# A change to a kernel

A Trainium2 kernel in raw Bass. Each change is traced through the code before it is run; then its result is given, and at the end why.

## The inputs

From the reference program:

~~~python
D_MODEL = 1024
BATCH = 1
SEQ = 1024
DEPTH = 1
GRID_W = 64
CTX_LEN = 256
D_SSD = D_MODEL
SSD_HEADDIM = 64
SSD_HEADS = D_SSD // SSD_HEADDIM
SSD_GROUPS = 4
SSD_HEADS_PER_GROUP = SSD_HEADS // SSD_GROUPS
SSD_STATE = 128
CONV_W = 5
CHUNK = 128
CONV_DIM = D_SSD + 2 * SSD_GROUPS * SSD_STATE
D_FOURIER = D_MODEL // 2
FOURIER_GROUPS = 4
FOURIER_CH = D_FOURIER // FOURIER_GROUPS
D_MIX = D_SSD + D_FOURIER
D_PROJ = D_SSD + CONV_DIM + 2 * SSD_HEADS + D_FOURIER
N_EXPERT_GROUPS = 4
EXPERTS_PER_GROUP = 8
N_EXPERTS = N_EXPERT_GROUPS * EXPERTS_PER_GROUP
TOP_K_INNER = 2
D_EXPERT = D_MODEL // 2
EXPERT_BLOCK = 128
EPS = 1e-6
SSM_WIDTH = D_MODEL // 2
SSM_GROUP_CH = 16
SSM_GROUPS = SSM_WIDTH // SSM_GROUP_CH
SSM_STATE = 64
SGU_WIDTH = D_MODEL // 2
SGU_HEADS = 8
SGU_HEAD_DIM = SGU_WIDTH // SGU_HEADS
SGU_CHUNK = 128
IN_WIDTH = SSM_WIDTH + 2 * SGU_WIDTH
N_GROUPS = 4
N_EXPERTS_2 = N_GROUPS * EXPERTS_PER_GROUP
TOP_K = 2
D_FF_EXPERT = D_MODEL // 2
def setup_inputs(seed=0):
    out = dict(first_inputs(seed))
    for name, value in second_inputs(seed + 1).items():
        if name != "x":
            out[name + "_2"] = value
    return out
def setup_inputs(seed=0):
    import zlib
    import numpy as np
    out = dict(_drawn_inputs(seed))
    spreads = {}
    factors = {}
    for name, (base, spread) in spreads.items():
        noise = np.random.default_rng([zlib.crc32(name.encode()), seed]).standard_normal(out[name].shape)
        drawn = base * np.exp(spread * noise) if base else spread * noise
        out[name] = jnp.asarray(drawn.astype(out[name].dtype))
    for name, factor in factors.items():
        out[name] = (out[name] * factor).astype(out[name].dtype)
    return out
~~~

## The kernel

This version passes the check below. Parts that the changes do not touch are left out, as marked.

~~~python
import math
from contextlib import ExitStack
import concourse.bass as bass
from concourse import mybir
P = 128
D = 1024
SEQ = 1024
T = SEQ // P
J = D // P
N_EXPERTS = 32
SB = 64
PAIR = P + SB
NPAIR = 32
EPS = 1e-6
# ... lines 15 to 21 stand in the diff
I32 = mybir.dt.int32
# ... lines 23 to 26 left out
def bc(ap, n, axis):
    wide = ap.unsqueeze(axis)
# ... lines 29 to 31 left out
def moe_phase(nc, tag, x_in, mod, norm_w, w_rg, b_rg, w_re, b_re, w_gate, w_up, w_down, yrows, pool_dma, keep):
    xr_dram = nc.dram_tensor(f"{tag}_xr", (SEQ, D), F32, kind="Internal").ap()
    blk_dram = nc.dram_tensor(f"{tag}_blk", (1, 4 * NPAIR), I32, kind="Internal").ap()
    x_t = x_in.rearrange("(t p) d -> t p d", p=P)
    xr_t = xr_dram.rearrange("(t p) d -> t p d", p=P)
    NE, NG = w_gate.shape[0], w_re.shape[0]
# ... lines 38 to 44 stand in the diff
            return ctx.enter_context(nc.sbuf_tensor(f"{tag}_{name}", shape, dt))
        def sem(name):
            return ctx.enter_context(nc.semaphore(f"{tag}_{name}"))
        def kept(name, shape, dt=F32):
            return keep.enter_context(nc.sbuf_tensor(f"{tag}_{name}", shape, dt))
        X, ident = kept("X", [P, T, D]), kept("ident", [P, P])
        gate1, gate2, ss, rstd = (kept(n, [P, T]) for n in ("gate1", "gate2", "ss", "rstd"))
        pos1, pos2 = kept("pos1", [P, T], I32), kept("pos2", [P, T], I32)
        NB = NPAIR + 2
# ... lines 54 to 70 stand in the diff
            def sb2(name, shape, dt=F32):
                return c2.enter_context(nc.sbuf_tensor(f"{tag}_{name}", shape, dt))
            def ps2(name, shape, dt=F32):
                return c2.enter_context(nc.psum_tensor(f"{tag}_{name}", shape, dt))
# ... lines 75 to 85 left out
            SU = sb2("SU", [P, P])
            ones = sb2("ones", [P, P])
            iota_e = sb2("iota_e", [P, NE])
            iota_p = sb2("iota_p", [P, 1])
            tokf = sb2("tokf", [P, T])
            iota_s = sb2("iota_s", [P, NHI])
# ... lines 92 to 120 left out
            half, npair, over, gain = (sb2(n, [P, 1]) for n in ("half", "npair", "over", "gain"))
# ... lines 122 to 124 left out
            posf = sb2("posf", [P, T])
# ... lines 126 to 132 stand in the diff
            ps_l = ps2("ps_l", [P, T, 64])
# ... lines 134 to 139 stand in the diff
            s_sh = sem("sh")
# ... lines 141 to 146 left out
            s_xs = sem("xs")
# ... lines 148 to 153 left out
            s_M = sem("M")
# ... lines 155 to 161 stand in the diff
                @block.sync
                def _(sp):
                    for t in range(T):
                        sp.dma_start(X[:, t, :], x_t[t]).then_inc(s_x[t], 16)
                        if t == 0:
                            sp.dma_start(srow[:, :], mod[4 * D:5 * D].partition_broadcast(P)).then_inc(s_par, 16)
                            sp.dma_start(nrow[:, :], norm_w.partition_broadcast(P)).then_inc(s_par, 16)
                        if t == 1:
                            sp.dma_start(shrow[:, :], mod[3 * D:4 * D].partition_broadcast(P)).then_inc(s_sh, 16)
# ... lines 171 to 174 left out
                    sp.dma_start(br[:, NG:NG + NE], b_re.rearrange("g e -> (g e)").partition_broadcast(P)).then_inc(s_br, 16)
# ... lines 176 to 184 stand in the diff
                def _(pool):
                    nc.gpsimd.iota(iota_e[:, :], [[1, NE]], base=0, channel_multiplier=0,
                                   allow_small_or_imprecise_dtypes=True).then_inc(s_const, 1)
                    nc.gpsimd.iota(iota_p[:, :], [[0, 1]], base=0, channel_multiplier=1,
# ... lines 189 to 197 left out
                    nc.gpsimd.memset(ones[:, :], 1.0).then_inc(s_const, 1)
                    pool.wait_ge(s_const, 7)
                    nc.gpsimd.affine_select(out=SU[:, :], in_=ones[:, :], compare_op=ALU.is_gt, fill=0.0, base=0,
                                            pattern=[[1, P]], channel_multiplier=-1).then_inc(s_const, 1)
                    nc.gpsimd.affine_select(out=ident[:, :], in_=ones[:, :], compare_op=ALU.is_equal, fill=0.0,
                                            base=0, pattern=[[1, P]], channel_multiplier=-1).then_inc(s_const, 1)
# ... lines 204 to 214 stand in the diff
                                                 bounds_check=SEQ - 1, oob_is_err=False).then_inc(s_xb[0], 16)
                    nc.gpsimd.indirect_dma_start(x_b[:, :], None, xr_half,
                                                 bass.IndirectOffsetOnAxis(ap=idx_b[:, 0:1], axis=0),
                                                 bounds_check=2 * SEQ - 1, oob_is_err=False).then_inc(s_xb[1], 16)
# ... lines 219 to 250 left out
                def _(pe):
# ... lines 252 to 287 left out
                    pe.wait_ge(s_step, 2)
                    busy(12)
                    pe.wait_ge(s_step, 3)
                    busy(24)
                    for k in range(2):
                        b = [dict(start=(k == 0 and t == 0), stop=(k == 1 and t == T - 1)) for t in range(T)]
                        pe.wait_ge(s_pos, k + 1)
                        for t in range(T):
                            blocks = oh[:, k, t, :].rearrange("p (i c) -> p c i", c=3)
# ... lines 297 to 302 stand in the diff
                    def link(ins):
                        n[0] += 1
                        ins.then_inc(s_d, 1)
                        v.wait_ge(s_d, n[0])
# ... lines 307 to 433 left out
                    nc.vector.tensor_scalar(idx_a[:, :], ps_f[:, 0, :], float(PAD), None, ALU.add).then_inc(s_fi, 1)
                    nc.vector.tensor_scalar(idx_b[:, :], ps_f[:, 1, :], 2.0, upper[:, 0:1], ALU.mult, ALU.add).then_inc(s_fi, 1)
# ... lines 436 to 438 left out
                    link(nc.vector.tensor_reduce(idf[:, 3:4], early[:, :], AX.X, ALU.add))
                    link(nc.vector.tensor_tensor(isbig[:, :], iota_p[:, :], n_big, ALU.is_lt))
                    link(nc.vector.tensor_tensor(idf[:, 0:1], idf[:, 0:1], idf[:, 3:4], ALU.subtract))
                    link(nc.vector.scalar_tensor_tensor(out=idf[:, 0:1], in0=idf[:, 0:1], scalar=isbig[:, 0:1], in1=idf[:, 3:4],
                                                        op0=ALU.mult, op1=ALU.add))
# ... lines 444 to 455 stand in the diff
    blk_dram = nc.dram_tensor(f"{tag}_blk", (1, 4 * NPAIR), I32, kind="Internal").ap()
    out_t = x_out.rearrange("(t p) d -> t p d", p=P)
    xr_t = xr_dram.rearrange("(t p) d -> t p d", p=P)
    NE, NG = w_gate.shape[0], w_re.shape[0]
# ... lines 460 to 466 stand in the diff
            return ctx.enter_context(nc.sbuf_tensor(f"{tag}_{name}", shape, dt))
        def sem(name):
            return ctx.enter_context(nc.semaphore(f"{tag}_{name}"))
        X = sb("X", [P, T, D])
        ident = sb("ident", [P, P])
        NB = NPAIR + 2
        NHI = NB * PAIR // SB
# ... lines 474 to 479 stand in the diff
        with ExitStack() as products_only:
            mixed, mixed_bytes = alloc(products_only, tag)
# ... lines 482 to 495 stand in the diff
            size = [4 * (D + D // 2 + 12 * WF)]
            def sb2(name, shape, dt=F32):
                size[0] += 4 * math.prod(shape[1:])
                return c2.enter_context(nc.sbuf_tensor(f"{tag}_{name}", shape, dt))
            def ps2(name, shape, dt=F32):
                return c2.enter_context(nc.psum_tensor(f"{tag}_{name}", shape, dt))
# ... lines 502 to 506 left out
            nbig, nsml, thr, bend, send, bst, sst, sbase, bbase, early = (
# ... lines 508 to 514 stand in the diff
            xs = sb2("xs", [P, RXS, D])
# ... lines 516 to 521 left out
            SU, ones = sb2("SU", [P, P]), sb2("ones", [P, P])
            iota_e, iota_p = sb2("iota_e", [P, NE]), sb2("iota_p", [P, 1])
            tokf, iota_s = sb2("tokf", [P, T]), sb2("iota_s", [P, NHI])
            at_a, at_b = sb2("at_a", [P, NB]), sb2("at_b", [P, NB])
# ... lines 526 to 531 left out
            acc = ps2("acc", [P, 2, D])
            ps_t = ps2("ps_t", [P, J, P])
# ... lines 534 to 544 stand in the diff
                nc, tag, c2, sem, mixed, xs, X, acc, s_mm, s_y, s_x)
            with nc.Block() as block:
                @block.sync
                def _(sp):
                    mix_load(sp)
                    sp.dma_start(srow[:, :], mod[4 * D:5 * D].partition_broadcast(P)).then_inc(s_par, 16)
                    sp.dma_start(nrow, norm_w.partition_broadcast(P)).then_inc(s_par, 16)
                    sp.dma_start(shrow[:, :], mod[3 * D:4 * D].partition_broadcast(P)).then_inc(s_sh, 16)
# ... lines 553 to 559 left out
                    mix_residual(sp, T - 1)
# ... lines 561 to 575 stand in the diff
                def _(pool):
                    nc.gpsimd.iota(iota_e[:, :], [[1, NE]], base=0, channel_multiplier=0,
                                   allow_small_or_imprecise_dtypes=True).then_inc(s_const, 1)
                    nc.gpsimd.iota(iota_p[:, :], [[0, 1]], base=0, channel_multiplier=1,
# ... lines 580 to 588 left out
                    nc.gpsimd.memset(ones[:, :], 1.0).then_inc(s_const, 1)
                    pool.wait_ge(s_const, 7)
                    nc.gpsimd.affine_select(out=SU[:, :], in_=ones[:, :], compare_op=ALU.is_gt, fill=0.0, base=0,
                                            pattern=[[1, P]], channel_multiplier=-1).then_inc(s_const, 1)
                    nc.gpsimd.affine_select(out=ident[:, :], in_=ones[:, :], compare_op=ALU.is_equal, fill=0.0,
                                            base=0, pattern=[[1, P]], channel_multiplier=-1).then_inc(s_const, 1)
# ... lines 595 to 606 stand in the diff
                                                 bounds_check=SEQ - 1, oob_is_err=False).then_inc(s_xb[0], 16)
                    nc.gpsimd.indirect_dma_start(x_b[:, :], None, xr_half,
                                                 bass.IndirectOffsetOnAxis(ap=idx_b[:, 0:1], axis=0),
                                                 bounds_check=2 * SEQ - 1, oob_is_err=False).then_inc(s_xb[1], 16)
# ... lines 611 to 638 left out
                def _(pe):
# ... lines 640 to 642 left out
                    def turn(u):
# ... lines 644 to 682 left out
                    pe.wait_ge(s_step, 1)
                    busy(12)
                    pe.wait_ge(s_step, 2)
                    busy(24)
                    for k in range(2):
                        b = [dict(start=(k == 0 and t == 0), stop=(k == 1 and t == T - 1)) for t in range(T)]
                        pe.wait_ge(s_pos, k + 1)
                        for t in range(T):
                            blocks = oh[:, k, t, :].rearrange("p (i c) -> p c i", c=3)
# ... lines 692 to 697 stand in the diff
                    def link(ins):
                        n[0] += 1
                        ins.then_inc(s_d, 1)
                        v.wait_ge(s_d, n[0])
# ... lines 702 to 832 left out
                    nc.vector.tensor_scalar(idx_a[:, :], ps_f[:, 0, :], float(PAD), None, ALU.add).then_inc(s_fi, 1)
                    nc.vector.tensor_scalar(idx_b[:, :], ps_f[:, 1, :], 2.0, upper[:, 0:1], ALU.mult, ALU.add).then_inc(s_fi, 1)
# ... lines 835 to 838 left out
                    link(nc.vector.tensor_tensor(isbig[:, :], iota_p[:, :], n_big, ALU.is_lt))
                    link(nc.vector.tensor_tensor(idf[:, 0:1], idf[:, 0:1], idf[:, 3:4], ALU.subtract))
                    link(nc.vector.scalar_tensor_tensor(out=idf[:, 0:1], in0=idf[:, 0:1], scalar=isbig[:, 0:1], in1=idf[:, 3:4],
                                                        op0=ALU.mult, op1=ALU.add))
# ... lines 843 to 854 stand in the diff
    def alloc(to, tag):
        wh, wl = (to.enter_context(nc.sbuf_tensor(f"{tag}_{n}", [P, K, D], F32R)) for n in ("wh", "wl"))
        mh, ml = (to.enter_context(nc.sbuf_tensor(f"{tag}_{n}", [P, K, SEQ], F32R)) for n in ("mh", "ml"))
        grow = to.enter_context(nc.sbuf_tensor(f"{tag}_grow", [P, D], F32))
        return (wh, wl, mh, ml, grow), 4 * (2 * K * D + 2 * K * SEQ + D)
    def programs(nc, tag, ctx, sem, mixed, ring, X, acc, s_mm, s_y, s_x):
# ... lines 861 to 885 left out
        def step(t, k):
# ... lines 887 to 893 left out
        def first(pe):
# ... lines 895 to 916 left out
def moe_tail(nc, tag, sem, X, x_a, ident, ss, rstd, gate1, gate2, pos1, pos2, yrows, s_ga, final_w, out_t):
    NF = D // 2
    with ExitStack() as c2:
        def sb2(name, shape, dt=F32):
            return c2.enter_context(nc.sbuf_tensor(f"{tag}_{name}", shape, dt))
# ... lines 922 to 927 left out
        acc = c2.enter_context(nc.psum_tensor(f"{tag}_cacc", [P, 4, D], F32))
        s_mm = sem("cmm")
        s_row = sem("row")
# ... lines 931 to 938 left out
        with nc.Block() as block:
# ... lines 940 to 951 left out
                def link(ins):
                    n[0] += 1
                    ins.then_inc(s_v, 1)
                    v.wait_ge(s_v, n[0])
# ... lines 956 to 997 left out
            def _(sp):
                sp.dma_start(frow[:, :], final_w.partition_broadcast(P)).then_inc(s_row, 16)
                for t in range(T):
# ... lines 1001 to 1007 stand in the diff
    assert WF == JF // 2 * D and D == 2 * NF
    with ExitStack() as ctx:
        def sb(name, shape, dt=F32):
            return ctx.enter_context(nc.sbuf_tensor(f"{tag}_{name}", shape, dt))
        def ps(name, shape):
            return ctx.enter_context(nc.psum_tensor(f"{tag}_{name}", shape, F32))
# ... lines 1014 to 1019 stand in the diff
        hT_ah, hT_al = sb("hTah", [P, JF, P], F32R), sb("hTal", [P, JF, P], F32R)
        ring_h, ring_l = sb("ringh", [P, 2, WF], F32R), sb("ringl", [P, 2, WF], F32R)
        y_a, y_b = sb("yra", [P, D]), sb("yrb", [P, NF])
        g2a, g2b = sb("g2a", [P, D]), sb("g2b", [P, NF])
        ps_x = ps("ps_x", [P, J, P])
        ps_ga, ps_ua = ps("ps_ga", [P, NF]), ps("ps_ua", [P, NF])
        ps_b = ps("ps_b", [P, 2, HF])
# ... lines 1027 to 1033 stand in the diff
        s_wh, s_wl, s_ring, s_xTh, s_hTl = (sem(k) for k in ("wh", "wl", "ring", "xTh", "hTl"))
        s_ya, s_yb, s_one, s_g2 = (sem(k) for k in ("yca", "ycb", "one", "g2"))
        y_half = yrows.rearrange("s (h d) -> (s h) d", h=2)
        def pairs(eng):
            return eng.value_load(blk_dram[0:1, 2:3], min_val=2, max_val=NPAIR)
        with nc.Block() as block:
            @block.sync
            def _(sp):
                n = pairs(sp)
# ... lines 1043 to 1075 stand in the diff
                def scatter(i, idx, row, dst, y, s_y, r, rows):
                    pool.wait_ge(s_y, i + 2)
                    pool.sem_inc(s_one, 1)
                    nc.gpsimd.tensor_copy(row[:, :], idx[:, bass.ds(i, 1)]).then_inc(s_to[r], 1)
                    pool.wait_ge(s_to[r], i + 1)
# ... lines 1081 to 1096 stand in the diff
                def rows_a(turn):
                    pe.wait_ge(s_xb[0], 16 * turn + 16)
                    pe.wait_ge(s_xTb, turn)
                    for j in range(J):
                        last = nc.tensor.transpose(ps_x[:, j, :], x_a[:, j::J], ident[:, :])
                    last.then_inc(s_xta, 1)
                def rows_b(turn):
                    pe.wait_ge(s_xb[1], 16 * turn + 16)
                    pe.sem_inc(s_one, 1)
# ... lines 1106 to 1162 left out
                with pe.Fori(0, n) as i:
# ... lines 1164 to 1188 left out
                        down_b(i, h)
# ... lines 1190 to 1196 stand in the diff
                act.sem_inc(s_sila, 1)
                def high(p, h):
                    nc.scalar.activation(ring_h[:, h, :], w_a[p][:, h * WF:(h + 1) * WF], ACT.Copy).then_inc(s_wh, 1)
# ... lines 1200 to 1205 stand in the diff
                        act.wait_ge(s_ring, 6 * i + h + 1)
# ... lines 1207 to 1209 left out
                    act.wait_ge(s_wa[2], 16 * i + 16)
# ... lines 1211 to 1216 left out
                    act.wait_ge(s_wa[0], 16 * i + 32)
                    act.wait_ge(s_ring, 6 * i + 5)
                    high(0, 0)
                    act.wait_ge(s_ring, 6 * i + 6)
# ... lines 1221 to 1227 stand in the diff
                    v.wait_ge(s_xt, turn + 2)
                    nc.vector.tensor_copy(xT[:, :, :], ps).then_inc(s_xT, 1)
                def wide_T(turn):
                    v.wait_ge(s_xta, turn + 2)
                    nc.vector.tensor_copy(xT_ah[:, :, :], ps_x[:, :, :]).then_inc(s_xTh, 1)
                    v.wait_ge(s_xTh, turn + 1)
                    nc.vector.tensor_tensor(xT_al[:, :, :], ps_x[:, :, :], xT_ah[:, :, :].bitcast(F32), ALU.subtract).then_inc(s_xTa, 1)
                def low(p, h, q):
# ... lines 1236 to 1246 stand in the diff
                    low(2, 0, 6 * i + 4)
# ... lines 1248 to 1259 left out
                    wide_T(i + 1)
# ... lines 1261 to 1271 stand in the diff
class Chain:
# ... lines 1273 to 1279 left out
def mod_phase(nc, rows, w, b, out):
# ... lines 1281 to 1283 left out
    with ExitStack() as ctx:
        cs = ctx.enter_context(nc.sbuf_tensor("mod_c", [P, n_r, J], F32))
        sg = ctx.enter_context(nc.sbuf_tensor("mod_s", [P, n_r, J], F32))
        row = ctx.enter_context(nc.sbuf_tensor("mod_r", [P, G3, 512], F32))
        ring = ctx.enter_context(nc.sbuf_tensor("mod_ring", [P, R, NQ4, 512], F32))
        acc = ctx.enter_context(nc.psum_tensor("mod_acc", [P, G3, 512], F32))
        s_w = [ctx.enter_context(nc.semaphore(f"mod_w{r}")) for r in range(R)]
        s_c, s_b, s_silu, s_mm, s_row, s_out = (ctx.enter_context(nc.semaphore(f"mod_{k}"))
# ... lines 1292 to 1333 left out
def mod_tiles(nc, ctx, parts, acc):
# ... lines 1335 to 1340 left out
    row = ctx.enter_context(nc.sbuf_tensor("mt_row", [P, NG, 512], F32))
    ring = ctx.enter_context(nc.sbuf_tensor("mt_ring", [P, R, NQ4, 512], F32))
    s_w = [ctx.enter_context(nc.semaphore(f"mt_w{r}")) for r in range(R)]
    s_c, s_b, s_mm, s_row, s_out = (ctx.enter_context(nc.semaphore(f"mt_{k}"))
# ... lines 1345 to 1395 left out
    src, w, b, out = part
    R, NA, MC = ring.shape[1], macc.shape[1], ring.shape[2]
    n_c, n = w.shape[1] // MC, MC // NQ4
    s_w = [ctx.enter_context(nc.semaphore(f"{tag}_w{r}")) for r in range(R)]
# ... lines 1400 to 1468 left out
    order = [(0, 0), (1, 0), (0, 1), (0, 2), (1, 1), (1, 2)]
# ... lines 1470 to 1476 left out
        def sb(name, shape, dt_=F32):
            return ctx.enter_context(nc.sbuf_tensor(f"xp_{name}", shape, dt_))
        def sem(name):
            return ctx.enter_context(nc.semaphore(f"xp_{name}"))
# ... lines 1481 to 1484 left out
        rows = sb("rows", [NROW, P])
# ... lines 1486 to 1498 left out
        first = [min(J * NMC, s) for s in (0, 5, 10, 15, 20, 24, 28, 32)]
# ... lines 1500 to 1514 left out
        acc = ctx.enter_context(nc.psum_tensor("xp_acc", [P, 4, 512], F32))
# ... lines 1516 to 1518 left out
        s_to = [sem(f"to{r}") for r in range(4)]
        s_o = [sem(f"o{r}") for r in range(RO)]
        s_one, s_mask, s_cin, s_ct, s_cw, s_par, s_col, s_din = (
            sem(k) for k in ("one", "mask", "cin", "ct", "cw", "par", "col", "din"))
        s_sq, s_var, s_sd, s_rstd, s_xs, s_tr, s_nev, s_th, s_tl = (
            sem(k) for k in ("sq", "var", "sd", "rstd", "xs", "tr", "nev", "th", "tl"))
# ... lines 1525 to 1554 left out
                def weights(n):
                    c0, nc_ = columns(n)
                    if n >= 2:
                        sp.wait_ge(s_lo, n - 1)
                    sp.dma_start(raw[:, n % 2, :, 0:nc_], w_v[:, :, c0:c0 + nc_]).then_inc(s_raw[n % 2], 16)
# ... lines 1560 to 1922 left out
        def sb(name, shape):
            return ctx.enter_context(nc.sbuf_tensor(f"ss_{name}", shape, F32))
        def ps(name, shape):
            return ctx.enter_context(nc.psum_tensor(f"ss_{name}", shape, F32))
        def sem(name):
            return ctx.enter_context(nc.semaphore(f"ss_{name}"))
# ... lines 1929 to 2171 left out
    C, NB = G * P, 2
    CB = C // NB
    with ExitStack() as ctx:
        def sb(name, shape):
            return ctx.enter_context(nc.sbuf_tensor(f"fo_{name}", shape, F32))
        def ps(name, shape):
            return ctx.enter_context(nc.psum_tensor(f"fo_{name}", shape, F32))
        def sem(name):
            return ctx.enter_context(nc.semaphore(f"fo_{name}"))
# ... lines 2181 to 2193 left out
        s_in, s_rt, s_w, s_cw, s_u, s_ev, s_v, s_g, s_o, s_oe, s_ol = (
            sem(k) for k in ("in", "rt", "w", "cw", "u", "ev", "v", "g", "o", "oe", "ol"))
# ... lines 2196 to 2311 left out
        for u, (src, _, _) in enumerate(units):
# ... lines 2313 to 2329 left out
        def sb(name, shape, dt_=F32):
            return ctx.enter_context(nc.sbuf_tensor(f"{tag}_{name}", shape, dt_))
        def sem(name):
            return ctx.enter_context(nc.semaphore(f"{tag}_{name}"))
# ... lines 2334 to 2338 left out
        acc = ctx.enter_context(nc.psum_tensor(f"{tag}_acc", [P, TH, D], F32))
# ... lines 2340 to 2471 left out
        ident = top.enter_context(nc.sbuf_tensor("x1_ident", [P, P], F32))
# ... lines 2473 to 2475 left out
            def sb(name, shape):
                return mid.enter_context(nc.sbuf_tensor(f"x1_{name}", shape, F32))
# ... lines 2478 to 2521 left out
        acc = ctx.enter_context(nc.psum_tensor("mg_acc", [P, 4, 2, 512], F32))
# ... lines 2523 to 2586 left out
    X, ident, gate1, gate2, ss1, rstd1, pos1, pos2, s_ga = combine
    NF = D // 2
    U0, A0, G0 = M2, 2 * M2, 3 * M2
    L0 = G0 + 2 * D // P
    NCH, NB = L0 + M2, G0 + 2
# ... lines 2592 to 2597 left out
    order = [(0, 0), (1, 0), (0, 1), (1, 1)] + [(n, g) for n in range(2, NCH) for g in range(2)]
# ... lines 2599 to 2611 left out
        def sb(name, shape, dt_=F32, to=ctx):
            return to.enter_context(nc.sbuf_tensor(f"xq_{name}", shape, dt_))
        def sem(name):
            return ctx.enter_context(nc.semaphore(f"xq_{name}"))
# ... lines 2616 to 2627 left out
        acc = ctx.enter_context(nc.psum_tensor("xq_acc", [P, 4, 512], F32))
# ... lines 2629 to 2636 left out
        def weights(sp, n):
            if n >= 2:
                sp.wait_ge(s_lo, n - 1)
            sp.dma_start(raw[:, n % 2, 0:rows_of(n), :], source(n)).then_inc(s_raw[n % 2], 16)
# ... lines 2641 to 3413 left out
        pool_dma = [ctx.enter_context(nc.semaphore(f"pool_dma{k}")) for k in range(2 * POOL_DMA_SEMAPHORES)]
# ... lines 3415 to 3417 left out
    yrows = nc.dram_tensor("yrows", (NPAIR * PAIR, D), F32, kind="Internal").ap()
# ... lines 3419 to 3455 left out
~~~

## The check

Each version is built for the chip and then run in the instruction-level simulator with its race detector on. The run must end, and the outputs must be finite and agree with the reference within bounds. A version can fail by a data race, a semaphore race, a deadlock, NaN or inf, wrong values, a read of memory that it has not written, or a refusal by the build. The simulator fills memory that was never written with NaN and refuses most reads of bytes that still belong to an earlier tile.

## Change 1, to the kernel above

~~~diff
--- before.py
+++ after.py
@@ -15,7 +15,7 @@
 NEG = -1e30
 ROUND = 1.5 * 2.0 ** 23
 TINY = 1e-37
-POOL_DMA_SEMAPHORES = 8
+POOL_DMA_SEMAPHORES = 11
 PAD = 4 * SEQ
 F32 = mybir.dt.float32
 F32R = mybir.dt.float32r
@@ -38,7 +38,7 @@
     EG = NE // NG
     NF = w_gate.shape[2]
     JF = NF // P
-    s_xb, s_ga, s_ys = pool_dma[0:2], pool_dma[2:6], pool_dma[6:8]
+    s_xb, s_ga, s_ys, s_wa = pool_dma[0:2], pool_dma[2:6], pool_dma[6:8], pool_dma[8:11]
     xr_half = xr_dram.rearrange("s (h d) -> (s h) d", h=2)
     with ExitStack() as ctx:
         def sb(name, shape, dt=F32):
@@ -54,17 +54,15 @@
         NHI = NB * PAIR // SB
         WF = J // 2 * NF
         idx_a, idx_b, out_a, out_b = (sb(n, [P, NB], I32) for n in ("idxa", "idxb", "outa", "outb"))
+        idx_w, first = sb("idxw", [P, NB], I32), sb("first", [P, 1], I32)
         x_a, x_b = sb("xa", [P, D]), sb("xb", [P, D // 2])
         w_a = [sb(f"wa{p}", [P, 2 * WF]) for p in range(3)]
         w_b = [sb(f"wb{p}", [P, WF]) for p in range(6)]
-        s_wa = [sem(f"wa{p}") for p in range(3)]
         s_wb = [sem(f"wb{p}") for p in range(6)]
-        ga_dram, ua_dram = (w.rearrange("e (p j) f -> e p (j f)", j=J) for w in (w_gate, w_up))
+        wide = [w.rearrange("e (p j) f -> (e p) (j f)", j=J) for w in (w_gate, w_up)]
+        wide.append(w_down.rearrange("e (p c) d -> (e p) (c d)", c=JF))
         gb_dram, ub_dram = (w.rearrange("e (h p j) f -> e h p (j f)", h=2, j=J // 2) for w in (w_gate, w_up))
-        da_dram = w_down.rearrange("e (p c) d -> e p (c d)", c=JF)
         db_dram = w_down.rearrange("e (h p c) d -> e h p (c d)", h=2, c=2)
-        def piece_a(e, p):
-            return (ga_dram, ua_dram, da_dram)[p][e]
         def piece_b(e, p):
             return (gb_dram, ub_dram)[p // 2][e][p % 2] if p < 4 else db_dram[e][p - 4]
         with ExitStack() as c2:
@@ -126,7 +124,8 @@
             early = sb2("early", [P, NE])
             later = sb2("later", [P, 1])
             isbig, upper, back = (sb2(n, [P, 1]) for n in ("isbig", "upper", "back"))
-            at_a, at_b, pad_a, pad_b = (sb2(n, [P, NB]) for n in ("at_a", "at_b", "pad_a", "pad_b"))
+            at_a, at_b, pad_a, pad_b, spread, weight, again = (
+                sb2(n, [P, NB]) for n in ("at_a", "at_b", "pad_a", "pad_b", "spread", "weight", "again"))
             idf = sb2("idf", [P, 4])
             ids = sb2("ids", [P, 4], I32)
             ps_t = ps2("ps_t", [P, 2, J, P])
@@ -134,6 +133,7 @@
             ps_q = ps2("ps_q", [P, 2, 512])
             ps_r, ps_c = (ps_q[:, 0, h * T * NE:(h + 1) * T * NE].rearrange("p (t e) -> p t e", e=NE) for h in range(2))
             ps_f = ps_q[:, 1, 0:2 * NB].rearrange("p (c i) -> p c i", c=2)
+            ps_e = ps_q[:, 0, 0:NB]
             s_x = [sem(f"x{i}") for i in range(T)]
             s_par = sem("par")
             s_wr, s_br, s_wrc = sem("wr"), sem("br"), sem("wrc")
@@ -155,7 +155,7 @@
             s_rank = sem("rank")
             s_pos = sem("pos")
             s_blk = sem("blk")
-            s_ft, s_fi, s_step, s_zero = sem("ft"), sem("fi"), sem("step"), sem("zero")
+            s_ft, s_fi, s_step, s_zero, s_spread, s_we = (sem(k) for k in ("ft", "fi", "step", "zero", "spread", "we"))
             s_st = sem("st")
             s_sr = [sem(f"sr{r}") for r in range(RXS)]
             with nc.Block() as block:
@@ -176,9 +176,8 @@
                     for t in range(T):
                         sp.wait_ge(s_xs, t + 1)
                         sp.dma_start(xr_t[t], xs[:, t % RXS, :]).then_inc(s_sr[t % RXS], 16)
-                    for w, s_w, ps in ((w_a, s_wa, (0, 1)), (w_b, s_wb, range(4)), (w_a, s_wa, (2,)), (w_b, s_wb, (4, 5))):
-                        for p in ps:
-                            sp.dma_start(w[p][:, :], piece_a(0, p) if w is w_a else piece_b(1, p)).then_inc(s_w[p], 16)
+                    for p in range(6):
+                        sp.dma_start(w_b[p][:, :], piece_b(1, p)).then_inc(s_wb[p], 16)
                     for r in range(RXS):
                         sp.wait_ge(s_sr[r], 16 * (T // RXS))
                 @block.gpsimd
@@ -204,11 +203,17 @@
                     pool.wait_ge(s_wr, 32)
                     nc.gpsimd.tensor_copy(wr[:, :, 0:NG], wrg[:, :, :]).then_inc(s_wrc, 1)
                     nc.gpsimd.tensor_copy(wr[:, :, NG:NG + NE].rearrange("p j (g e) -> p g j e", g=NG), wre[:, :, :, :]).then_inc(s_wrc, 1)
+                    nc.gpsimd.iota(first[:, :], [[0, 1]], base=0, channel_multiplier=1).then_inc(s_zero, 1)
+                    pool.wait_ge(s_xs, T)
+                    pool.wait_ge(s_zero, 1)
+                    for p in range(3):
+                        nc.gpsimd.indirect_dma_start(w_a[p][:, :], None, wide[p],
+                                                     bass.IndirectOffsetOnAxis(ap=first[:, 0:1], axis=0)).then_inc(s_wa[p], 16)
                     nc.gpsimd.memset(x_a[:, :], 0.0).then_inc(s_zero, 1)
                     nc.gpsimd.memset(x_b[:, :], 0.0).then_inc(s_zero, 1)
                     for r in range(RXS):
                         pool.wait_ge(s_sr[r], 16 * (T // RXS))
-                    pool.wait_ge(s_zero, 2)
+                    pool.wait_ge(s_zero, 3)
                     pool.wait_ge(s_fi, 2)
                     nc.gpsimd.indirect_dma_start(x_a[:, :], None, xr_dram,
                                                  bass.IndirectOffsetOnAxis(ap=idx_a[:, 0:1], axis=0),
@@ -297,6 +302,8 @@
                             nc.tensor.matmul(ps_f[0:SB, :, :], ol[:, k, t, :], blocks[:, 0:3:2, :], **b[t])
                             last = nc.tensor.matmul(ps_f[SB:P, :, :], ol[:, k, t, :], blocks[:, 1:3, :], **b[t])
                     last.then_inc(s_ft, 1)
+                    pe.wait_ge(s_spread, 1)
+                    nc.tensor.matmul(ps_e, ones[:, :], spread[:, :], start=True, stop=True).then_inc(s_we, 1)
                 @block.vector
                 def _(v):
                     n = [0]
@@ -444,12 +451,20 @@
                     link(nc.vector.tensor_scalar(idf[:, 0:2], idf[:, 0:2], float(NE - 1), None, ALU.min))
                     link(nc.vector.tensor_copy(idf[:, 2:3], npair[:, :]))
                     nc.vector.tensor_copy(ids[:, :], idf[:, :]).then_inc(s_blk, 1)
+                    nc.vector.tensor_scalar(spread[:, :], ident[:, 0:NB], idf[:, 0:1], None, ALU.mult).then_inc(s_spread, 1)
                     nc.vector.tensor_scalar(pad_a[:, :], ps_f[:, 0, :], -0.5, 8.0 * NPAIR * PAIR, ALU.is_gt, ALU.mult)
                     link(nc.vector.tensor_scalar(pad_b[:, :], ps_f[:, 1, :], -0.5, 8.0 * NPAIR * PAIR, ALU.is_gt, ALU.mult))
                     link(nc.vector.tensor_tensor(out_a[:, :], pad_a[:, :], at_a[:, :], ALU.add))
                     link(nc.vector.scalar_tensor_tensor(out=out_b[:, :], in0=pad_b[:, :], scalar=back[:, 0:1], in1=at_b[:, :],
                                                         op0=ALU.add, op1=ALU.add))
-        expert_pairs(nc, tag, w_a, w_b, s_wa, s_wb, piece_a, piece_b, NE, NF, xr_dram, xr_half, blk_dram, yrows, ident, s_xb, s_ys, sem, idx_a, idx_b, out_a, out_b, x_a, x_b, mod[5 * D:6 * D])
+                    v.wait_ge(s_we, 1)
+                    link(nc.vector.tensor_scalar(weight[:, :], ps_e, float(P), iota_p[:, 0:1], ALU.mult, ALU.add))
+                    link(nc.vector.tensor_tensor(again[:, 1:NB], weight[:, 1:NB], weight[:, 0:NB - 1], ALU.is_equal))
+                    link(nc.vector.scalar_tensor_tensor(out=again[:, 1:NB], in0=iota_s[:, 1:NB], scalar=npair[:, 0:1],
+                                                        in1=again[:, 1:NB], op0=ALU.is_ge, op1=ALU.add))
+                    link(nc.vector.scalar_tensor_tensor(out=idx_w[:, 1:NB], in0=again[:, 1:NB], scalar=8.0 * NE * P,
+                                                        in1=weight[:, 1:NB], op0=ALU.mult, op1=ALU.add))
+        expert_pairs(nc, tag, w_a, w_b, s_wa, s_wb, wide, idx_w, piece_b, NE, NF, xr_dram, xr_half, blk_dram, yrows, ident, s_xb, s_ys, sem, idx_a, idx_b, out_a, out_b, x_a, x_b, mod[5 * D:6 * D])
     return X, ident, gate1, gate2, ss, rstd, pos1, pos2, s_ga
 def mixed_moe(nc, tag, mix, mod, norm_w, w_rg, b_rg, w_re, b_re, w_gate, w_up, w_down, final_w, x_out, yrows, pool_dma):
     xr_dram = nc.dram_tensor(f"{tag}_xr", (SEQ, D), F32, kind="Internal").ap()
@@ -460,7 +475,7 @@
     EG = NE // NG
     NF = w_gate.shape[2]
     JF = NF // P
-    s_xb, s_ga, s_ys = pool_dma[0:2], pool_dma[2:6], pool_dma[6:8]
+    s_xb, s_ga, s_ys, s_wa = pool_dma[0:2], pool_dma[2:6], pool_dma[6:8], pool_dma[8:11]
     xr_half = xr_dram.rearrange("s (h d) -> (s h) d", h=2)
     with ExitStack() as ctx:
         def sb(name, shape, dt=F32):
@@ -474,6 +489,7 @@
         gate1, gate2, ss, rstd = (sb(n, [P, T]) for n in ("gate1", "gate2", "ss", "rstd"))
         pos1, pos2 = sb("pos1", [P, T], I32), sb("pos2", [P, T], I32)
         idx_a, idx_b, out_a, out_b = (sb(n, [P, NB], I32) for n in ("idxa", "idxb", "outa", "outb"))
+        idx_w, first = sb("idxw", [P, NB], I32), sb("first", [P, 1], I32)
         WF = J // 2 * NF
         RXS = 4
         alloc, programs = mix
@@ -482,14 +498,11 @@
         x_a, x_b = sb("xa", [P, D]), sb("xb", [P, D // 2])
         w_a = [sb(f"wa{p}", [P, 2 * WF]) for p in range(3)]
         w_b = [sb(f"wb{p}", [P, WF]) for p in range(6)]
-        s_wa = [sem(f"wa{p}") for p in range(3)]
         s_wb = [sem(f"wb{p}") for p in range(6)]
-        ga_dram, ua_dram = (w.rearrange("e (p j) f -> e p (j f)", j=J) for w in (w_gate, w_up))
+        wide = [w.rearrange("e (p j) f -> (e p) (j f)", j=J) for w in (w_gate, w_up)]
+        wide.append(w_down.rearrange("e (p c) d -> (e p) (c d)", c=JF))
         gb_dram, ub_dram = (w.rearrange("e (h p j) f -> e h p (j f)", h=2, j=J // 2) for w in (w_gate, w_up))
-        da_dram = w_down.rearrange("e (p c) d -> e p (c d)", c=JF)
         db_dram = w_down.rearrange("e (h p c) d -> e h p (c d)", h=2, c=2)
-        def piece_a(e, p):
-            return (ga_dram, ua_dram, da_dram)[p][e]
         def piece_b(e, p):
             return (gb_dram, ub_dram)[p // 2][e][p % 2] if p < 4 else db_dram[e][p - 4]
         with ExitStack() as c2:
@@ -508,7 +521,7 @@
                 sb2(n, [P, NE]) for n in ("nbig", "nsml", "thr", "bend", "send", "bst", "sst", "sbase", "bbase", "early"))
             half, npair, over, gain, later, isbig, upper, back = (
                 sb2(n, [P, 1]) for n in ("half", "npair", "over", "gain", "later", "isbig", "upper", "back"))
-            pad_a, pad_b = sb2("pad_a", [P, NB]), sb2("pad_b", [P, NB])
+            pad_a, pad_b, spread, weight, again = (sb2(n, [P, NB]) for n in ("pad_a", "pad_b", "spread", "weight", "again"))
             idf, ids = sb2("idf", [P, 4]), sb2("ids", [P, 4], I32)
             if mixed_bytes > size[0]:
                 sb2("pad", [P, (mixed_bytes - size[0]) // 4])
@@ -534,11 +547,13 @@
             ps_l = ps2("ps_l", [P, 2, 512])
             ps_n, ps_r = acc[:, 0, 0:NE], acc[:, 0, 512:512 + T * NE].rearrange("p (t e) -> p t e", e=NE)
             ps_f = acc[:, 1, 0:2 * NB].rearrange("p (c i) -> p c i", c=2)
+            ps_e = acc[:, 0, 0:NB]
             s_x = [sem(f"x{i}") for i in range(T)]
             s_par, s_sh, s_wr, s_br, s_wrc, s_const = (sem(k) for k in ("par", "sh", "wr", "br", "wrc", "const"))
             s_mm, s_y, s_sq, s_var, s_rstd, s_sqrt, s_xm, s_xs = (sem(k) for k in ("mm", "y", "sq", "var", "rstd", "sqrt", "xm", "xs"))
             s_tr, s_xT, s_log, s_lr, s_d, s_dg, s_eg, s_M, s_rank = (sem(k) for k in ("tr", "xT", "log", "lr", "dchain", "dg", "eg", "M", "rank"))
             s_pos, s_blk, s_ft, s_fi, s_step, s_st, s_zero = (sem(k) for k in ("pos", "blk", "ft", "fi", "step", "st", "zero"))
+            s_spread, s_we = sem("spread"), sem("we")
             s_sr = [sem(f"sr{r}") for r in range(RXS)]
             LAST = T - 1
             mix_load, mix_residual, mix_high, mix_low, mix_first, mix_tile, mix_evict, K, shares = programs(
@@ -561,15 +576,13 @@
                     def row_store(t):
                         sp.wait_ge(s_xs, t + 1)
                         sp.dma_start(xr_t[t], xs[:, t % RXS, :]).then_inc(s_sr[t % RXS], 16)
-                    order = [(w, s_w, p) for w, s_w, ps in ((w_a, s_wa, (0, 1)), (w_b, s_wb, range(4)),
-                                                            (w_a, s_wa, (2,)), (w_b, s_wb, (4, 5))) for p in ps]
                     for t in range(T - 1):
                         row_store(t)
                     sp.wait_ge(s_mm, LAST)
-                    for n, (w, s_w, p) in enumerate(order):
-                        if n == 1:
+                    for p in range(6):
+                        if p == 1:
                             row_store(T - 1)
-                        sp.dma_start(w[p][:, :], piece_a(0, p) if w is w_a else piece_b(1, p)).then_inc(s_w[p], 16)
+                        sp.dma_start(w_b[p][:, :], piece_b(1, p)).then_inc(s_wb[p], 16)
                     for r in range(RXS):
                         sp.wait_ge(s_sr[r], 16 * (T // RXS))
                 @block.gpsimd
@@ -595,12 +608,17 @@
                     pool.wait_ge(s_wr, 32)
                     nc.gpsimd.tensor_copy(wr[:, :, 0:NG], wrg[:, :, :]).then_inc(s_wrc, 1)
                     nc.gpsimd.tensor_copy(wr[:, :, NG:NG + NE].rearrange("p j (g e) -> p g j e", g=NG), wre[:, :, :, :]).then_inc(s_wrc, 1)
+                    nc.gpsimd.iota(first[:, :], [[0, 1]], base=0, channel_multiplier=1).then_inc(s_zero, 1)
                     pool.wait_ge(s_mm, LAST)
+                    pool.wait_ge(s_zero, 1)
+                    for p in range(3):
+                        nc.gpsimd.indirect_dma_start(w_a[p][:, :], None, wide[p],
+                                                     bass.IndirectOffsetOnAxis(ap=first[:, 0:1], axis=0)).then_inc(s_wa[p], 16)
                     nc.gpsimd.memset(x_a[:, :], 0.0).then_inc(s_zero, 1)
                     nc.gpsimd.memset(x_b[:, :], 0.0).then_inc(s_zero, 1)
                     for r in range(RXS):
                         pool.wait_ge(s_sr[r], 16 * (T // RXS))
-                    pool.wait_ge(s_zero, 2)
+                    pool.wait_ge(s_zero, 3)
                     pool.wait_ge(s_fi, 2)
                     nc.gpsimd.indirect_dma_start(x_a[:, :], None, xr_dram,
                                                  bass.IndirectOffsetOnAxis(ap=idx_a[:, 0:1], axis=0),
@@ -692,6 +710,8 @@
                             nc.tensor.matmul(ps_f[0:SB, :, :], ol[:, k, t, :], blocks[:, 0:3:2, :], **b[t])
                             last = nc.tensor.matmul(ps_f[SB:P, :, :], ol[:, k, t, :], blocks[:, 1:3, :], **b[t])
                     last.then_inc(s_ft, 1)
+                    pe.wait_ge(s_spread, 1)
+                    nc.tensor.matmul(ps_e, ones[:, :], spread[:, :], start=True, stop=True).then_inc(s_we, 1)
                 @block.vector
                 def _(v):
                     n = [0]
@@ -843,12 +863,20 @@
                     link(nc.vector.tensor_scalar(idf[:, 0:2], idf[:, 0:2], float(NE - 1), None, ALU.min))
                     link(nc.vector.tensor_copy(idf[:, 2:3], npair[:, :]))
                     nc.vector.tensor_copy(ids[:, :], idf[:, :]).then_inc(s_blk, 1)
+                    nc.vector.tensor_scalar(spread[:, :], ident[:, 0:NB], idf[:, 0:1], None, ALU.mult).then_inc(s_spread, 1)
                     nc.vector.tensor_scalar(pad_a[:, :], ps_f[:, 0, :], -0.5, 8.0 * NPAIR * PAIR, ALU.is_gt, ALU.mult)
                     link(nc.vector.tensor_scalar(pad_b[:, :], ps_f[:, 1, :], -0.5, 8.0 * NPAIR * PAIR, ALU.is_gt, ALU.mult))
                     link(nc.vector.tensor_tensor(out_a[:, :], pad_a[:, :], at_a[:, :], ALU.add))
                     link(nc.vector.scalar_tensor_tensor(out=out_b[:, :], in0=pad_b[:, :], scalar=back[:, 0:1], in1=at_b[:, :],
                                                         op0=ALU.add, op1=ALU.add))
-        expert_pairs(nc, tag, w_a, w_b, s_wa, s_wb, piece_a, piece_b, NE, NF, xr_dram, xr_half, blk_dram, yrows, ident, s_xb, s_ys, sem, idx_a, idx_b, out_a, out_b, x_a, x_b, mod[5 * D:6 * D])
+                    v.wait_ge(s_we, 1)
+                    link(nc.vector.tensor_scalar(weight[:, :], ps_e, float(P), iota_p[:, 0:1], ALU.mult, ALU.add))
+                    link(nc.vector.tensor_tensor(again[:, 1:NB], weight[:, 1:NB], weight[:, 0:NB - 1], ALU.is_equal))
+                    link(nc.vector.scalar_tensor_tensor(out=again[:, 1:NB], in0=iota_s[:, 1:NB], scalar=npair[:, 0:1],
+                                                        in1=again[:, 1:NB], op0=ALU.is_ge, op1=ALU.add))
+                    link(nc.vector.scalar_tensor_tensor(out=idx_w[:, 1:NB], in0=again[:, 1:NB], scalar=8.0 * NE * P,
+                                                        in1=weight[:, 1:NB], op0=ALU.mult, op1=ALU.add))
+        expert_pairs(nc, tag, w_a, w_b, s_wa, s_wb, wide, idx_w, piece_b, NE, NF, xr_dram, xr_half, blk_dram, yrows, ident, s_xb, s_ys, sem, idx_a, idx_b, out_a, out_b, x_a, x_b, mod[5 * D:6 * D])
         moe_tail(nc, tag, sem, X, x_a, ident, ss, rstd, gate1, gate2, pos1, pos2, yrows, s_ga, final_w, out_t)
 def mixed_output(nc, m_dram, w_v, x_rows, gate):
     K, R = D // P, 4
@@ -1001,7 +1029,7 @@
                     sp.wait_ge(s_f, t + 1)
                     sp.dma_start(out_t[t], X[:, t, :]).then_inc(s_out, 16)
                 sp.wait_ge(s_out, 16 * T)
-def expert_pairs(nc, tag, w_a, w_b, s_wa, s_wb, piece_a, piece_b, NE, NF, xr_dram, xr_half, blk_dram, yrows, ident, s_xb, s_ys, sem, idx_a, idx_b, out_a, out_b, x_a, x_b, g2):
+def expert_pairs(nc, tag, w_a, w_b, s_wa, s_wb, wide, idx_w, piece_b, NE, NF, xr_dram, xr_half, blk_dram, yrows, ident, s_xb, s_ys, sem, idx_a, idx_b, out_a, out_b, x_a, x_b, g2):
     JF = NF // P
     HF = NF // 2
     WF = J // 2 * NF
@@ -1014,6 +1042,7 @@
         xT_ah, xT_al = sb("xTah", [P, J, P], F32R), sb("xTal", [P, J, P], F32R)
         xT_b = sb("xTb", [P, J // 2, P])
         row_a, row_b, to_a, to_b = (sb(n, [P, 1], I32) for n in ("rowa", "rowb", "toa", "tob"))
+        row_w = [sb(f"roww{p}", [P, 1], I32) for p in range(3)]
         sil_a, sil_b = sb("sila", [P, NF]), sb("silb", [P, HF])
         hid_a, hid_b = sb("hida", [P, NF]), sb("hidb", [P, HF])
         hT_b = sb("hTb", [P, JF // 2, P])
@@ -1027,7 +1056,8 @@
         ps_h = ps("ps_h", [P, JF, P])
         ps_y = ps("ps_y", [P, D])
         s_used = sem("used")
-        s_row, s_to, s_free = ([sem(f"{k}{r}") for r in range(2)] for k in ("row", "to", "free"))
+        s_row, s_to = ([sem(f"{k}{r}") for r in range(2)] for k in ("row", "to"))
+        s_rw, s_clear = [sem(f"roww{p}") for p in range(3)], sem("clear")
         s_xta, s_xtb, s_xTa, s_xTb = (sem(k) for k in ("xta", "xtb", "xTa", "xTb"))
         s_sila, s_silb, s_hida, s_hidb = (sem(k) for k in ("sila", "silb", "hida", "hidb"))
         s_hta, s_htb, s_hTa, s_hTb = (sem(k) for k in ("hta", "htb", "hTa", "hTb"))
@@ -1043,33 +1073,23 @@
                 sp.sem_inc(s_used, 6)
                 sp.sem_inc(s_wl, 6)
                 with sp.Fori(1, n) as i:
-                    e_a = sp.value_load(blk_dram[0:1, bass.ds(4 * i, 1)], min_val=0, max_val=NE - 1)
-                    for p in range(2):
-                        sp.wait_ge(s_wl, 6 * i + 2 * p + 2)
-                        sp.dma_start(w_a[p][:, :], piece_a(e_a, p)).then_inc(s_wa[p], 16)
                     e_b = sp.value_load(blk_dram[0:1, bass.ds(4 * i + 1, 1)], min_val=0, max_val=NE - 1)
                     for p in range(4):
                         sp.wait_ge(s_used, 6 * i + p + 1)
                         sp.dma_start(w_b[p][:, :], piece_b(e_b, p)).then_inc(s_wb[p], 16)
-                    sp.wait_ge(s_wl, 6 * i + 6)
-                    sp.dma_start(w_a[2][:, :], piece_a(e_a, 2)).then_inc(s_wa[2], 16)
                     for p in (4, 5):
                         sp.wait_ge(s_used, 6 * i + p + 1)
                         sp.dma_start(w_b[p][:, :], piece_b(e_b, p)).then_inc(s_wb[p], 16)
-                sp.wait_ge(s_wa[0], 16 * n)
-                sp.sem_inc(s_wa[0], 16)
             @block.gpsimd
             def _(pool):
                 n = pairs(pool)
                 for s in (s_xta, s_xtb):
                     pool.sem_inc(s, 1)
-                for s in s_free:
-                    pool.sem_inc(s, 1)
-                def gather(i, idx, row, src, x, s_xt, r, rows):
-                    pool.wait_ge(s_xt, i + 2)
+                def gather(turn, wait, idx, row, src, x, s_xt, r, rows):
+                    pool.wait_ge(s_xt, wait + 1)
                     pool.sem_inc(s_one, 1)
-                    nc.gpsimd.tensor_copy(row[:, :], idx[:, bass.ds(i + 1, 1)]).then_inc(s_row[r], 1)
-                    pool.wait_ge(s_row[r], i + 1)
+                    nc.gpsimd.tensor_copy(row[:, :], idx[:, bass.ds(turn, 1)]).then_inc(s_row[r], 1)
+                    pool.wait_ge(s_row[r], wait)
                     pool.sem_inc(s_one, 1)
                     pool.indirect_dma_start(x[:, :], None, src, bass.IndirectOffsetOnAxis(ap=row[:, :], axis=0),
                                             bounds_check=rows - 1, oob_is_err=False).then_inc(s_xb[r], 16)
@@ -1081,16 +1101,35 @@
                     pool.sem_inc(s_one, 1)
                     pool.indirect_dma_start(dst, bass.IndirectOffsetOnAxis(ap=row[:, :], axis=0), y[:, :], None,
                                             bounds_check=rows - 1, oob_is_err=False).then_inc(s_ys[r], 16)
+                def weights(i, p):
+                    pool.wait_ge(s_wl, 6 * i + 2 * p + 8)
+                    pool.sem_inc(s_one, 1)
+                    nc.gpsimd.tensor_copy(row_w[p][:, :], idx_w[:, bass.ds(i + 1, 1)]).then_inc(s_rw[p], 1)
+                    pool.wait_ge(s_rw[p], i + 1)
+                    pool.sem_inc(s_one, 1)
+                    pool.indirect_dma_start(w_a[p][:, :], None, wide[p], bass.IndirectOffsetOnAxis(ap=row_w[p][:, :], axis=0),
+                                            bounds_check=NE * P - 1, oob_is_err=False).then_inc(s_wa[p], 16)
+                nc.gpsimd.memset(y_a[:, :], 0.0).then_inc(s_clear, 1)
+                nc.gpsimd.memset(y_b[:, :], 0.0).then_inc(s_clear, 1)
+                pool.wait_ge(s_clear, 2)
+                pool.indirect_dma_start(yrows, bass.IndirectOffsetOnAxis(ap=out_a[:, NPAIR + 1:], axis=0), y_a[:, :], None,
+                                        bounds_check=NPAIR * PAIR - 1, oob_is_err=False).then_inc(s_ys[0], 16)
+                pool.indirect_dma_start(y_half, bass.IndirectOffsetOnAxis(ap=out_b[:, NPAIR + 1:], axis=0), y_b[:, :], None,
+                                        bounds_check=2 * NPAIR * PAIR - 1, oob_is_err=False).then_inc(s_ys[1], 16)
+                gather(1, 1, idx_a, row_a, xr_dram, x_a, s_xta, 0, SEQ)
                 with pool.Fori(0, n) as i:
-                    gather(i, idx_a, row_a, xr_dram, x_a, s_xta, 0, SEQ)
+                    gather(i + 1, i + 1, idx_b, row_b, xr_half, x_b, s_xtb, 1, 2 * SEQ)
+                    for p in range(3):
+                        weights(i, p)
+                    gather(i + 2, i + 2, idx_a, row_a, xr_dram, x_a, s_xta, 0, SEQ)
                     scatter(i, out_a, to_a, yrows, y_a, s_ya, 0, NPAIR * PAIR)
                     scatter(i, out_b, to_b, y_half, y_b, s_yb, 1, 2 * NPAIR * PAIR)
-                    gather(i, idx_b, row_b, xr_half, x_b, s_xtb, 1, 2 * SEQ)
-                    for r in range(2):
-                        pool.wait_ge(s_ys[r], 16 * i + 16)
-                        pool.sem_inc(s_free[r], 1)
-                for r in range(2):
-                    pool.wait_ge(s_xb[r], 16 * n + 16)
+                pool.wait_ge(s_xb[0], 16 * n + 32)
+                pool.sem_inc(s_one, 1)
+                pool.wait_ge(s_xb[1], 16 * n + 16)
+                pool.sem_inc(s_one, 1)
+                for s in (*s_ys, *s_wa):
+                    pool.wait_ge(s, 16 * n + 16)
                     pool.sem_inc(s_one, 1)
             @block.tensor
             def _(pe):
@@ -1190,7 +1229,6 @@
                     rows_b(i + 1)
             @block.scalar
             def _(act):
-                n = pairs(act)
                 act.dma_start(g2a[:, :], g2.partition_broadcast(P)).then_inc(s_g2, 16)
                 for d in range(2):
                     act.dma_start(g2b[d * SB:(d + 1) * SB, :], g2[d * NF:(d + 1) * NF].partition_broadcast(SB)).then_inc(s_g2, 16)
@@ -1200,6 +1238,7 @@
                 act.wait_ge(s_wa[0], 16)
                 for h in range(2):
                     high(0, h)
+                n = pairs(act)
                 with act.Fori(0, n) as i:
                     act.wait_ge(s_wa[1], 16 * i + 16)
                     for h in range(2):
@@ -1221,7 +1260,6 @@
                     high(0, 1)
             @block.vector
             def _(v):
-                n = pairs(v)
                 for s in (s_hida, s_hidb, s_hta, s_htb, s_hTb, s_ya, s_yb):
                     v.sem_inc(s, 1)
                 def rows_T(ps, xT, turn, s_xt, s_xT):
@@ -1236,11 +1274,12 @@
                     v.wait_ge(s_wh, q + 1)
                     nc.vector.tensor_tensor(ring_l[:, h, :], w_a[p][:, h * WF:(h + 1) * WF], ring_h[:, h, :].bitcast(F32),
                                             ALU.subtract).then_inc(s_wl, 1)
+                wide_T(0)
                 for h in range(2):
                     low(0, h, h)
-                wide_T(0)
                 rows_T(ps_x[:, 0:J // 2, :], xT_b, 0, s_xtb, s_xTb)
                 v.wait_ge(s_g2, 48)
+                n = pairs(v)
                 with v.Fori(0, n) as i:
                     for h in range(2):
                         low(1, h, 6 * i + h + 2)
@@ -1261,11 +1300,11 @@
                     v.wait_ge(s_htb, i + 2)
                     nc.vector.tensor_copy(hT_b[:, :, :], ps_h[:, 0:2, :]).then_inc(s_hTb, 1)
                     v.wait_ge(s_ring, 6 * i + 6)
-                    v.wait_ge(s_free[0], i + 1)
+                    v.wait_ge(s_ys[0], 16 * i + 16)
                     nc.vector.tensor_tensor(y_a[:, :], ps_y[:, :], g2a[:, :], ALU.mult).then_inc(s_ya, 1)
                     low(0, 0, 6 * i + 6)
                     v.wait_ge(s_used, 6 * i + 12)
-                    v.wait_ge(s_free[1], i + 1)
+                    v.wait_ge(s_ys[1], 16 * i + 16)
                     nc.vector.tensor_tensor(y_b[:, :], ps_b[:, :, :].rearrange("p a f -> p (a f)"), g2b[:, :], ALU.mult).then_inc(s_yb, 1)
                     low(0, 1, 6 * i + 7)
                     rows_T(ps_x[:, 0:J // 2, :], xT_b, i + 1, s_xtb, s_xTb)
~~~

### Trace

1. Diff, in order.
   - `POOL_DMA_SEMAPHORES` goes from 8 to 11; `s_wa` becomes `pool_dma[8:11]`.
   - New `idx_w` [P,34] I32 and `first` [P,1] I32; `wide` replaces `piece_a`.
   - New `spread`, `weight`, `again` [P,34]; `ps_e` in PSUM; `s_spread`, `s_we`.
   - SP stops loading `w_a`; Pool loads it through `first`; `s_zero` now ends at 3.
   - PE adds one ones-matmul; Vector builds `idx_w`.
   - `mixed_moe` gets the same, with Pool's loads behind `s_mm >= LAST`.
   - `expert_pairs`: `row_w`, `s_rw`, `s_clear` are added and `s_free` is removed. Pool does the weight gathers, `x_a` is gathered one turn earlier, a dummy scatter precedes the loop, `pairs` loads move, and `wide_T(0)` precedes the first `low`.

2. Shapes of `wide`. One gate or up row is 8 x 512 = 4096 floats and a down row is 4 x 1024 = 4096. `w_a[p]` is 2*WF = 2 x 2048 = 4096. `first` holds 0..127, so expert 0 is fetched as `piece_a(0, p)` did. The iota increments `s_zero` to 1 and Pool waits for 1 before using it. The memsets make 3, and the wait is 3. The Trainium skill assigns indirect DMAs to GPSIMD, so the issuing engine is legal.

3. Who writes `ps_e`'s inputs? `spread = ident[:, 0:NB] * idf[:, 0:1]` follows linked writes of `idf`. `ident` comes from Pool, and the PE transposes whose products Vector has already consumed use it. The ones-matmul sums over partitions, giving column c = `idf[c,0]`, at most 31. The PE waits for `s_spread`, and Vector waits for `s_we` before reading.

4. Can `ps_e` collide in PSUM? In `moe_phase` it is bank 0 of `ps_q`, over `ps_r`, while Vector's concurrent `pad_a`/`pad_b` reads are of bank 1. In `mixed_moe`, `acc[:,0,...]` starts two banks before `acc[:,1,...]`, which holds `ps_f`. The data under `ps_e` is read by Vector in linked instructions ahead of `idf`, so it is consumed before `s_spread`. The matmul has `start=True`, so stale bits do not matter.

5. `idx_w` values. `weight[p,c] = 128*e_c + p`, maximum 4095. `again` is 0, 1 or 2; any nonzero value adds at least 32768, beyond `bounds_check` 4095, so that load is skipped and the old weights stay. For column 1 the comparison is with column 0, whose weights are the preloaded expert 0; the previous version also ran pair 0 on expert 0. Column n meets `iota_s >= npair` if `iota_s` counts by one; its iota line is left out. Column 0 is never written; the loop reads `i + 1`, that is 1..n, so it is never read.

6. Weight gathers against their readers. `weights(i,p)` waits for `s_wl >= 6i+2p+8`. At i=0 that is 8, 10, 12; SP gives 6, and `low(0,*)`, `low(1,*)`, `low(2,*)` give two each. Could Vector alone reach 8 before SP's increment? Its seventh increment is `low(0,0,6)`, which needs `s_wh` from ACT's `high(0,0)` behind `s_wa[0] >= 32`, hence `weights(0,0)`. Vector alone stops at 6, so 8 truly contains SP's 6. At i=5 the waits are 38, 40, 42. At i=n-1, p=2 the wait is 6n+6, and the final total is 6n+8. Each `low` follows its `high`, so both readers have finished.

7. `row_w[p]` is rewritten at trip i. The wait on `s_wl` implies that `high` ran after `s_wa[p] >= 16i+16`, so gather i-1 has landed. `s_rw[p]` reaches i+1 before the DMA. Completion is taken only from semaphores, as the Trainium skill requires for dependent DMAs.

8. `s_wa` totals. The preload gives 16 and n trips give 16n+16. ACT's last wait is 16(n-1)+32 = 16n+16. The removed SP lines topped up exactly that amount; Pool's nth gather now supplies it.

9. `x_a` pipelining. `gather(1, 1, ...)` waits for `s_xta >= 2`, which is Pool's 1 plus `rows_a(0)`. In the loop `gather(i+2, i+2)` waits for i+3, after `rows_a(i+1)`. `s_row[0]` is 1, then i+2. `rows_a(i+1)` waits for 16i+32, supplied by the gather for turn i+1. The total is 16n+32, as the tail waits. The largest index is 31+2 = 33 in a width of 34.

10. Could Pool's new order deadlock? At trip i, gather b needs `rows_b(i)`, fed by the previous trip. The weight gathers need `low` steps through `low(2,1)`, fed by earlier loads. The gather for i+2 needs `rows_a(i+1)`, whose data is already requested. None needs scatter i, which comes later on Pool. Vector's `y_a` at i=0 needs `s_ys[0] >= 16`, from the dummy scatter before the loop. Some PE loop lines are left out, but `wide_T(i+1)` stands before `y_a` in Vector's order, so `rows_a(i+1)` is not behind scatter i. No cycle is found.

11. Removed `s_free`. Vector waits directly for `s_ys[r] >= 16i+16` before overwriting `y`. Scatter i+1 waits for `s_ya`/`s_yb` at i+3, after Vector saw scatter i complete, which protects `to_a`/`to_b` too. The dummy scatters read memset tiles after `s_clear >= 2`. Their column 33 is an empty pair with padding of 8*NPAIR*PAIR, so no row is written. The tail totals are 16n+16.

12. Earlier loads over mixed storage. `mixed` is released before `x_a`, `w_a`, `w_b` are allocated. With K=8, `wh` is 0-32 KiB and `wl` is 32-64 KiB; `w_a` lies at 6-54 KiB and `w_b[0]` at 54-62 KiB. Formerly only `w_a[0]` and the memsets ran right after `s_mm >= LAST`; the rest followed `row_store(T-1)`. Is 7 the end of the products? The increments are left out. Eight tiles with two accumulators and a joint `mix_first` fit seven, and the old accesses over `wh` needed that meaning. `grow`, read by later eviction, lies at 128 KiB, beyond these buffers. `w_b[1]` onward still follows the row store.

13. Vector and ACT starts. `wide_T(0)` needs Pool's 1 on `s_xta` and `rows_a(0)`, and `low(0,*)` needs ACT's preloop `high`; neither depends on the other. `pairs` still precedes each loop. SBUF growth is a few hundred bytes; the full total cannot be formed.

14. Forecast. No printed line breaks a count or an order. The riskiest new access is the early fill of `w_a[1]`, `w_a[2]` and `w_b[0]` over the mixed operands, closed by `wait_ge(s_mm, LAST)`. The next is the reuse of `w_a` in the loop, closed by `pool.wait_ge(s_wl, 6 * i + 2 * p + 8)`. A pass is expected, with some doubt left by the unseen lines.

Verdict before the run: it passes the check (chance of passing: 77 in 100).

### Result

The version passed the check. It also gave the right result on a Trainium2 chip.

## Why change 1 passed

A near version failed with a data race:

~~~text
RaceCondition: Single-core race (core 0)
READ(m2_ml) without proper synchronization with prior op WRITE(m2_first) which is Pool instruction #355, but this READ is only synchronized with Pool instructions through #354.
Prior Instruction I-13477 :  PL Iota out=[dt.int32@m2_first_set:[[1, 128], [1, 1]]] pattern=[[0, 1]] base=0 channel_multiplier=1  update:S[m2_zero]++1
Current Instruction I-13849 :  PE Matmult out=[dt.float32@m2_acc_set:[[2048, 128], [1, 512]]] in=[dt.float32r@m2_wh_set+1024:[[8192, 128], [1, 512]], dt.float32r@m2_ml_set+1536:[[8192, 128], [1, 128]]] start_tensor_calc=False stop_tensor_calc=False tile_size=(128, 128) tile_position=(0, 0) 
~~~

From that version to this one:

~~~diff
--- before.py
+++ after.py
@@ -55,8 +55,8 @@
         WF = J // 2 * NF
         idx_a, idx_b, out_a, out_b = (sb(n, [P, NB], I32) for n in ("idxa", "idxb", "outa", "outb"))
+        idx_w, first = sb("idxw", [P, NB], I32), sb("first", [P, 1], I32)
         x_a, x_b = sb("xa", [P, D]), sb("xb", [P, D // 2])
         w_a = [sb(f"wa{p}", [P, 2 * WF]) for p in range(3)]
         w_b = [sb(f"wb{p}", [P, WF]) for p in range(6)]
-        idx_w, first = sb("idxw", [P, NB], I32), sb("first", [P, 1], I32)
         s_wb = [sem(f"wb{p}") for p in range(6)]
         wide = [w.rearrange("e (p j) f -> (e p) (j f)", j=J) for w in (w_gate, w_up)]
@@ -490,4 +490,5 @@
         pos1, pos2 = sb("pos1", [P, T], I32), sb("pos2", [P, T], I32)
         idx_a, idx_b, out_a, out_b = (sb(n, [P, NB], I32) for n in ("idxa", "idxb", "outa", "outb"))
+        idx_w, first = sb("idxw", [P, NB], I32), sb("first", [P, 1], I32)
         WF = J // 2 * NF
         RXS = 4
@@ -498,5 +499,4 @@
         w_a = [sb(f"wa{p}", [P, 2 * WF]) for p in range(3)]
         w_b = [sb(f"wb{p}", [P, WF]) for p in range(6)]
-        idx_w, first = sb("idxw", [P, NB], I32), sb("first", [P, 1], I32)
         s_wb = [sem(f"wb{p}") for p in range(6)]
         wide = [w.rearrange("e (p j) f -> (e p) (j f)", j=J) for w in (w_gate, w_up)]
~~~

The most fragile new access is the iota into `first` in `mixed_moe`. It is issued before `pool.wait_ge(s_mm, LAST)`, so nothing orders it after the residual products. It is safe only because of where `first` lives: `idx_w, first = sb("idxw", ...), sb("first", ...)` stands before `mixed, mixed_bytes = alloc(products_only, tag)`, so its bytes are not shared with the mixed operands.

In the near version the same line followed `w_b`. `alloc` holds `wh`, `wl`, `mh`, `ml` at 32 KiB each, so `ml` covers 96 to 128 KiB from that base. After `products_only` closes, `x_a` and `x_b` take 6 KiB, `w_a` 48 KiB and `w_b` 48 KiB. `idx_w` and `first` then start at 102 KiB, inside `ml`. The message names exactly this pair: Pool iota I-13477 writes `m2_first`, and PE matmult I-13849 reads `m2_ml` with synchronization only through Pool #354, one short of #355.

The deciding rule comes from the code and the message: bytes reused from the product operands need an order against the products. The fills of `w_a` have `s_mm`; the iota has none. In `moe_phase` the printed code shows no such operand storage.

The trace in hindsight. The forecast was right. Step 12 was the deciding one and came near: it laid `x_a`, `w_a` and `w_b` over the mixed operands and closed them by `s_mm >= LAST`. It never placed `first` or `idx_w`, and step 2 checked the iota only against `s_zero`, so the one new write ahead of that wait went unexamined. Step 5 rested on the left-out `iota_s` line, step 10 on left-out PE lines, and step 12 inferred the count of 7 without the increments. The pass settles these doubts for the simulator, and the correct chip result supports them on the run made.

To carry over. When a change adds a small buffer and an early write to it in a kernel that reuses a closed allocation scope, compute the buffer's offset against the old operands and check whether the write stands before the wait that ends their use.
